# A change to a kernel

A Trainium2 kernel in raw Bass. Each change is traced through the code before it is run; then its result is given, and at the end why.

## The inputs

From the reference program:

~~~python
D_MODEL = 1024
BATCH = 1
SEQ = 512
DEPTH = 2
GRID_W = 64
CTX_LEN = 256
EPS = 1e-6
RET_HEADS = 8
RET_DV = D_MODEL // RET_HEADS
RET_DK = RET_DV // 2
RET_CHUNK = 128
ROPE_BASE = 10000.0
CONF_WIDTH = D_MODEL // 2
CONF_TAPS = 31
HY_WIDTH = D_MODEL // 2
HY_ORDER = 2
HY_SHORT_TAPS = 3
HY_BANDS = 16
HY_EMB = 2 * HY_BANDS + 1
HY_HIDDEN = 64
HY_DECAY_SHORT_PCT = 0.3
HY_DECAY_LONG_PCT = 1.5
HY_DECAY_TARGET = 1e-2
PEER_HEADS = 8
PEER_NKEYS = 128
PEER_EXPERTS = PEER_NKEYS * PEER_NKEYS
PEER_DKEY = D_MODEL // PEER_HEADS
PEER_TOPK = 16
PEER_TOKEN_BLOCK = 128
N_BRANCH = 3
OFF_Q = 0
OFF_K = OFF_Q + RET_HEADS * RET_DK
OFF_V = OFF_K + RET_HEADS * RET_DK
OFF_G = OFF_V + RET_HEADS * RET_DV
OFF_CONF = OFF_G + RET_HEADS * RET_DV
OFF_HY = OFF_CONF + 2 * CONF_WIDTH
OFF_GATE = OFF_HY + (HY_ORDER + 1) * HY_WIDTH
IN_COLS = OFF_GATE + N_BRANCH * D_MODEL
kernel_name = "hybrid_retention_conformer_hyena_peer_dit"
~~~

The reference program's inputs, by name, type and shape:

~~~text
x: float32 [1, 512, 1024]
c: float32 [1, 1024]
ctx: float32 [1, 256, 1024]
c_ctx: float32 [1024]
ada_w: float32 [2, 1024, 6144]
ada_b: float32 [2, 6144]
norm1_g: float32 [2, 1024]
norm2_g: float32 [2, 1024]
w_in: float32 [2, 1024, 8704]
ret_decay_logit: float32 [2, 2, 8]
ret_gn_g: float32 [2, 1024]
w_br_ret: float32 [2, 1024, 1024]
conf_dw_w: float32 [2, 31, 512]
conf_dw_b: float32 [2, 512]
conf_ln_g: float32 [2, 512]
conf_ln_b: float32 [2, 512]
w_br_conf: float32 [2, 512, 1024]
hy_short_w: float32 [2, 3, 1536]
hy_short_b: float32 [2, 1536]
hy_w1: float32 [2, 33, 64]
hy_b1: float32 [2, 64]
hy_freq: float32 [2, 64]
hy_w2: float32 [2, 64, 64]
hy_b2: float32 [2, 64]
hy_w3: float32 [2, 64, 2048]
hy_b3: float32 [2, 2048]
hy_bias: float32 [2, 2, 512]
w_br_hy: float32 [2, 512, 1024]
w_out: float32 [2, 1024, 1024]
peer_wq: float32 [2, 1024, 1024]
peer_keys: float32 [2, 8, 2, 128, 64]
peer_u: float32 [2, 16384, 1024]
peer_v: float32 [2, 16384, 1024]
final_g: float32 [1024]
~~~

## The kernel

This version passes the check below. Parts that the changes do not touch are left out, as marked.

~~~python
import math
from contextlib import ExitStack
import numpy as np
import concourse.bass as bass
from concourse import mybir
F32 = mybir.dt.float32
U32 = mybir.dt.uint32
F32R = mybir.dt.float32r
BF16 = mybir.dt.bfloat16
ALU = mybir.AluOpType
ACT = mybir.ActivationFunctionType
AX = mybir.AxisListType
ds = bass.ds
P = 128
D = 1024
KC = D // P
SEQ, CTX = 512, 256
DEPTH = 2
# ... lines 19 to 38 left out
        self.sem = stack.enter_context(nc.semaphore(name))
        self.base = 0
    def at(self, n):
        return n + self.base
    def add(self, n):
        self.base += n
def build(nc, xT, cT, ctxT, final_g, ada, mix, peer_u, peer_uv, peer_rows, peer_v, par, hw1, hw2, hw3, keys, k_mats, k_rope,
          k_dec, k_decc, k_feat_x, k_feat_c, k_win_x, k_win_c, k_dft_x, k_dft_c, out):
    stack = ExitStack()
    with stack:
        M0 = -(-(14208 + NPAR + 265) // 8) * 8
# ... lines 50 to 55 left out
        ctx_rows_d = nc.dram_tensor("ctx_rows_scratch", (2, P, D), F32, kind="Internal").ap()
        ctx_ids_d = nc.dram_tensor("ctx_ids_scratch", (2, P, P), U32, kind="Internal").ap()
# ... lines 58 to 62 left out
        bank_free = new("bank_free")
# ... lines 64 to 89 left out
        ctx_in, ctx_free, ctx_gelu = new("ctx_slots_loaded"), new("ctx_rows_free"), new("ctx_gelu_ready")
# ... lines 91 to 97 left out
        def area(at, *shape):
            n = int(np.prod(shape))
            v = flat(at, n)
            if len(shape) == 2:
                v = v.rearrange("p (a b) -> p a b", b=shape[1])
            if len(shape) == 3:
                v = v.rearrange("p (a b c) -> p a b c", b=shape[1], c=shape[2])
            return v
# ... lines 106 to 142 left out
        def v_block(l, i):
            return peer_uv[l * NK * P + i * P:l * NK * P + (i + 1) * P, D:2 * D]
# ... lines 145 to 149 left out
        def load_ahead(eng, n):
            at, j = place[0] + 4, 0
            ahead = order[at:at + n]
            while j < len(ahead):
                kind, l, first = ahead[j]
                whole = 4
                while ahead[j + whole - 1:j + whole + 1][1:] == [(kind, l, first + whole)]:
                    whole += 4
                if kind != "peer" and whole > 4:
                    with eng.Fori(0, whole // 4) as i:
                        for k in range(4):
                            eng.wait_ge(blocks_done.sem, blocks_done.at(4 * i + (j + k + 1)))
                            eng.dma_start(ring[:, k, :], tables[kind][l, ds(4 * i + (first + k), 1)].rearrange("o p n -> p (o n)"))\
# ... lines 163 to 168 left out
        def streamed(n, products):
            place[0] += n
            blocks_done.add(n)
            bank_free.add(products)
            for k in range(4):
                loaded[k].add(16 * n // 4)
        def pe_linear(pe, first, n, act, T):
            with pe.Fori(0, n // 4) as i:
                for k in range(4):
                    pe.wait_ge(loaded[k].sem, loaded[k].at(16 * i + (4 * first + 16)))
                    pe.wait_ge(bank_free.sem, bank_free.at(4 * i + (first + k + 1)))
# ... lines 180 to 186 left out
        def pe_products(pe, out, lhs, rhs, first, last):
            for j, (x, y) in enumerate(((0, 0), (0, 1), (1, 0))):
                done = pe.matmul(out, lhs[x], rhs[y], start=first and j == 0, stop=last and j == 2)
# ... lines 190 to 228 left out
        def pe_split_block(pe, hi2, first, n0, j, k, x, T):
            pe.wait_ge(block_lo.sem, block_lo.at(j + (n0 + k + 1)))
            pe.wait_ge(bank_free.sem, bank_free.at(j + (first + k + 1)))
            for kc in range(KC):
                c = slice(kc * P, (kc + 1) * P)
                last = pe_products(pe, ps[:, k, 0:T], (hi2[:, k % 2, c], ring_lo[:, k, c]),
                                   (x[0][:, kc, :], x[1][:, kc, :]), kc == 0, kc == KC - 1)
            last.then_inc(blocks_done.sem, 1)
        def pe_split_linear(pe, hi2, first, n0, n, x, T):
            with pe.Fori(0, n // 4) as i:
                for k in range(4):
                    pe_split_block(pe, hi2, first, n0, 4 * i, k, x, T)
        def pe_linear_after_norm(pe, hi2, n, x, T):
            for j in range(2, n):
                pe_split_block(pe, hi2, 0, 0, 4 * (j // 4), j % 4, x, T)
        ctx_weight = area(M0 + 38312, P)
        ctx_id = area(M0 + 38160, P).bitcast(U32)
        ctx_gate = area(M0 + 38032, P)
        ctx_h = area(M0 + 37008, D)
        ctx_out = area(8192, D)
        def gather_ctx(pool, table, bufs, first, end, freed=0):
            for q in range(end - first):
                if q >= len(bufs):
                    pool.wait_ge(ctx_free.sem, ctx_free.at(freed + q - len(bufs) + 1))
                pool.indirect_dma_start(bufs[q % len(bufs)], None, table,
                                        bass.IndirectOffsetOnAxis(ap=ctx_id[:, first + q:first + q + 1], axis=0))\
                    .then_inc(ctx_rows_in[q % len(bufs)].sem, 16)
        def rows_landed(dve, bufs, start, q, before):
            k = (q - start) % len(bufs)
# ... lines 258 to 267 stand in the diff
                dve.drain()
                dve.scalar_tensor_tensor(ctx_out, x, ctx_weight[:, q:q + 1], ctx_out, ALU.mult, ALU.add).then_inc(ctx_free.sem, 1)
        def shares(total, parts, first=0):
            at = [first + total * n // parts for n in range(parts + 1)]
            return list(zip(at, at[1:]))
        def counted_ctx(bufs, n):
            for k in range(len(bufs)):
                ctx_rows_in[k].add(16 * len(range(k, n, len(bufs))))
            ctx_free.add(n)
        filter_in = [new("filter_weights_loaded"), new("filter_window_loaded"), new("filter_dft_loaded")]
        def load_filter_weights(sp, l):
            at = M0 + 33920
            sp.dma_start(area(at, HID)[0:EMB, :], hw1[l]).then_inc(filter_in[0].sem, 16)
            sp.dma_start(area(at + 64, HID)[0:HID, :], hw2[l]).then_inc(filter_in[0].sem, 16)
            sp.dma_start(area(at + 128, 2048)[0:HID + 1, :], hw3[l]).then_inc(filter_in[0].sem, 16)
        def load_filter_features(sp, s):
            T = T_OF[s]
            k_feat = k_feat_x if s == "X" else k_feat_c
            sp.dma_start(area(M0 + 36096 + (512 if s == "C" else 0), T)[0:EMB, :], k_feat).then_inc(filter_in[0].sem, 16)
        def load_filter_tables(sp, s):
            nt = T_OF[s] // P
            k_win, k_dft = (k_win_x, k_dft_x) if s == "X" else (k_win_c, k_dft_c)
            sp.dma_start(area(M0 + 4224, nt * 1024), k_win).then_inc(filter_in[1].sem, 16)
            sp.dma_start(area(M0 + 16512, nt * T_OF[s]), k_dft[0]).then_inc(filter_in[2].sem, 16)
        with nc.Block() as block:
# ... lines 293 to 307 left out
            def _(act):
                act.wait_ge(consts_in.sem, consts_in.at(80))
                act.activation(cs_sig, cs, ACT.Sigmoid).then_inc(act_a.sem, 1)
            @block.vector
            def _(dve):
                dve.memset(eps, EPS)
                dve.memset(lt[:, 0, :], 0.0).then_inc(bank_free.sem, 4)
                dve.wait_ge(act_a.sem, act_a.at(1))
                dve.tensor_tensor(cs, cs, cs_sig, ALU.mult)
# ... lines 317 to 355 left out
                def _(sp):
                    load_ahead(sp, 48)
                @block.tensor
                def _(pe):
                    with pe.Fori(0, 4) as i:
                        pe_ada(pe, 3 * i)
                @block.scalar
                def _(act):
                    with act.Fori(0, 4) as i:
                        act_ada(act, 3 * i)
                @block.vector
                def _(dve):
                    dve_ada(dve)
# ... lines 369 to 372 left out
                def _(sp):
                    sp.dma_start(pars, par[l]).then_inc(consts_in.sem, 16)
                @block.scalar
                def _(act):
                    act.wait_ge(dve_a.sem, dve_a.at(1))
                    act.activation(lt[:, 1, :], lt[:, 0, :], ACT.Exp).then_inc(act_a.sem, 1)
# ... lines 379 to 444 left out
                def _(sp):
                    if l == 0 and s == "X":
                        load_filter_tables(sp, s)
                    sp.wait_ge(spectrum_made.sem, spectrum_made.at(2 * nt))
                    for o in range(2):
                        sp.dma_start(spec_d[SEG[s], o, :, 0:nt * 1024], flat(a + 3072 + nt * 1024 * o, nt * 1024))\
                          .then_inc(store_done.sem, 16)
                    sp.wait_ge(store_done.sem, store_done.at(32))
# ... lines 453 to 589 left out
                def _(pe):
                    for kc in range(KC):
                        pe.wait_ge(act_a.sem, act_a.at(kc + 1))
                        last = pe.matmul(ps[:, 7, 0:T], mean_d, dst[:, kc, :], start=kc == 0, stop=kc == KC - 1)
                    last.then_inc(pe_a.sem, 1)
                @block.vector
                def _(dve):
                    dve.wait_ge(root_ready.sem, root_ready.at(1))
                    dve.reciprocal(rs, rs)
                    dve.drain()
                    for kc in range(KC):
                        dve.tensor_tensor(dst[:, kc, :], res[s][:, kc, :], rs, ALU.mult).then_inc(dve_a.sem, 1)
# ... lines 602 to 667 left out
            m = {"T": T, "nt": T // P}
            b = M0
            m["u"] = area(b, 8, T)
            m["qk"] = area(b + 4096, 8 * T)
            m["merged"] = area(b + 4096, 8, T)
            m["v"] = area(b + 8192, m["nt"], 1024)
            m["fwd"] = area(b + 8192, m["nt"], 2, T // 2)
            m["k_dft"] = k_dft_x if s == "X" else k_dft_c
            m["g"] = area(b + 12288, 8 * T)
            m["cp"] = area(b + 16384, 4, T + 2 * HALF)
            m["hc"] = area(b + 18552, 4, T)
            m["hp"] = area(b + 20600, 12, T + 2)
            m["hp_flat"] = flat(b + 20600, 6168)
            m["rest"] = r = b + 26768
            m["ret"] = b + 18552
            m["project_split"] = (split_tensor("pu_hi" + s, r, KC, T), split_tensor("pu_lo" + s, r + 4096, KC, T),
                                  split_tensor("p_ring_hi" + s, r + 8192, 2, 1024))
            m["merge_split"] = (split_tensor("mu_hi" + s, b + 8192, KC, T), split_tensor("mu_lo" + s, b + 12288, KC, T),
                                split_tensor("m_ring_hi" + s, b + 16384, 2, 1024))
            m["branch_split"] = (split_tensor("hc_hi" + s, r + 2048, 4, T), split_tensor("hc_lo" + s, b + 20600, 4, T),
                                 split_tensor("z_hi" + s, r + 4096, 4, T), split_tensor("z_lo" + s, b + 22648, 4, T))
            return m
        both = {s: places(s) for s in ("C", "X")}
        r = both["X"]["rest"]
# ... lines 692 to 697 stand in the diff
            total = 44 if full else 12
            off = 0 if full else 4
            tmp = area(m["ret"], 4, T)
            qk, v, g = m["qk"], m["v"], m["g"]
            u_hi, u_lo, hi2 = m["project_split"]
            head_sum = lt[:, 3:5, 0:nt]
            bufs = [area(M0 + 20600 + 1024 * k, D) for k in range(6)]
            late = [area(m["ret"] + 1024 * k, D) for k in range(2)]
# ... lines 706 to 714 stand in the diff
                    if beside:
                        sp.dma_start(ctx_id, ctx_ids_d[1]).then_inc(ctx_in.sem, 16)
                        if beside == "adds":
                            sp.dma_start(ctx_gate, ctx_gates_d[1]).then_inc(ctx_in.sem, 16)
                        else:
                            sp.dma_start(ctx_h, ctx_rows_d[1]).then_inc(ctx_in.sem, 16)
                    load_ahead(sp, total)
                if beside:
                    @block.gpsimd
# ... lines 724 to 731 stand in the diff
                    with pe.Fori(0, 2) as i:
                        for k in range(4):
                            pe.wait_ge(loaded[k].sem, loaded[k].at(16 * i + (4 * n_qk + 16)))
                            pe.wait_ge(bank_free.sem, bank_free.at(4 * i + (n_qk + k + 1)))
                            for tt in range(nt):
                                for kc in range(KC):
                                    last = pe.matmul(ps[:, k, tt * P:(tt + 1) * P], m["u"][:, kc, tt * P:(tt + 1) * P],
                                                     ring[:, k, kc * P:(kc + 1) * P], start=kc == 0, stop=kc == KC - 1)
                            last.then_inc(blocks_done.sem, 1)
                    if full:
                        pe_split_linear(pe, hi2, 16, 8, 28, (u_hi, u_lo), T)
                @block.scalar
                def _(act):
                    def rounder(first, n0):
                        return lambda j, k: act_round_block(act, hi2, j + first, n0, k)
                    def sigmoid(first):
                        def finish(i, k):
                            act.wait_ge(blocks_done.sem, blocks_done.at(4 * i + (first + k + 1)))
                            act.wait_ge(bank_free.sem, bank_free.at(4 * i + (first + k + 1)))
                            act.activation(tmp[:, k, :], ps[:, k, 0:T], ACT.Sigmoid).then_inc(gate_ready.sem, 1)
                        return finish
                    def nothing(i, k):
                        pass
                    if beside == "adds":
                        act.activation(ctx_weight, ctx_weight, ACT.Gelu_apprx_tanh).then_inc(ctx_gelu.sem, 1)
# ... lines 757 to 763 left out
                def _(dve):
                    def rest(n0):
                        return lambda j, k: dve_rest_block(dve, hi2, j + n0, k)
                    def keep_qk(i, k):
                        dve.wait_ge(blocks_done.sem, blocks_done.at(4 * i + (k + 1)))
                        dve.tensor_copy(qk[:, ds(4 * T * i + (off + k) * T, T)], ps[:, k, 0:T]).then_inc(bank_free.sem, 1)
                    def keep_v(i, k):
# ... lines 771 to 774 left out
                        dve.scalar_tensor_tensor(v[:, :, ds(4 * P * i + k * P, P)], head_sum[:, k % 2].unsqueeze(2).broadcast_to([P, nt, P]),
                                                 -1.0 / DV, x, ALU.mult, ALU.add).then_inc(bank_free.sem, 1)
                    def keep_g(i, k):
                        dve.wait_ge(gate_ready.sem, gate_ready.at(4 * i + (k + 1)))
                        dve.tensor_tensor(g[:, ds(4 * T * i + k * T, T)], ps[:, k, 0:T], tmp[:, k, :], ALU.mult)\
                           .then_inc(bank_free.sem, 1)
                    cp_flat = m["cp"].rearrange("p a b -> p (a b)")
                    cstep = T + 2 * HALF
                    def keep_glu(i, k):
                        if k % 2:
                            dve.wait_ge(gate_ready.sem, gate_ready.at(2 * i + (8 + (k + 1) // 2)))
                            dve.tensor_tensor(cp_flat[:, ds(2 * cstep * i + (k // 2) * cstep + HALF, T)],
                                              ps[:, k - 1, 0:T], tmp[:, k, :], ALU.mult).then_inc(bank_free.sem, 2)
                    hp_flat = m["hp"].rearrange("p a b -> p (a b)")
                    hstep = T + 2
                    def with_ctx(keep, first):
                        def finish(i, k):
                            keep(i, k)
                            at, end = parts_of[first + 4 * i + k]
                            work = ctx_adds if beside == "adds" else ctx_dots
                            if first < 32:
                                work(dve, bufs, 0, at, end)
                            else:
                                work(dve, late, EARLY, at, end, bufs)
                        return finish if beside else keep
                    def keep_hp(i, k):
                        dve.wait_ge(blocks_done.sem, blocks_done.at(4 * i + (32 + k + 1)))
                        dve.tensor_copy(hp_flat[:, ds(4 * hstep * i + k * hstep + 1, T)], ps[:, k, 0:T]).then_inc(bank_free.sem, 1)
                    if beside:
                        dve.wait_ge(ctx_in.sem, ctx_in.at(32))
                    if beside == "adds":
                        dve.memset(ctx_out, 0.0)
                        dve.wait_ge(ctx_gelu.sem, ctx_gelu.at(1))
                        dve.tensor_tensor(ctx_weight, ctx_weight, ctx_gate, ALU.mult)
                        dve.drain()
                    skewed_after_norm(n_qk, rest(0), with_ctx(keep_qk, 0))
                    if beside:
# ... lines 812 to 817 left out
                    if full:
                        dve.memset(m["cp"][:, :, 0:HALF], 0.0)
                        dve.memset(m["cp"][:, :, HALF + T:], 0.0)
                        skewed(dve, 8, rest(8), with_ctx(keep_g, 16), False, True, beside)
                        skewed(dve, 8, rest(16), with_ctx(keep_glu, 24), True, True, beside)
# ... lines 823 to 825 left out
                        skewed(dve, 12, rest(24), with_ctx(keep_hp, 32), True, False, beside)
# ... lines 827 to 832 left out
            if beside:
                ctx_in.add(32)
                counted_ctx(bufs, EARLY)
                counted_ctx(late, LATE)
            if beside == "adds":
# ... lines 838 to 847 left out
                def _(sp):
                    sp.dma_start(cos, k_rope[0]).then_inc(consts_in.sem, 16)
                    sp.dma_start(sin, k_rope[1]).then_inc(consts_in.sem, 16)
                @block.tensor
                def _(pe):
                    for n in range(8):
                        if n >= 2:
                            pe.wait_ge(dve_a.sem, dve_a.at(n - 1))
                        pe.matmul(ps[:, n % 2, :], rotate, qk[:, n * 512:(n + 1) * 512], start=True, stop=True)\
                          .then_inc(pe_a.sem, 1)
                @block.vector
                def _(dve):
                    dve.wait_ge(consts_in.sem, consts_in.at(32))
                    for n in range(8):
                        x = qk[:, n * 512:(n + 1) * 512]
                        dve.wait_ge(pe_a.sem, pe_a.at(n + 1))
                        dve.tensor_tensor(t[:, n % 2, :], ps[:, n % 2, :], sin, ALU.mult).then_inc(dve_a.sem, 1)
                        dve.tensor_tensor(x, x, cos, ALU.mult)
                        dve.drain()
                        dve.tensor_tensor(x, x, t[:, n % 2, :], ALU.add)
# ... lines 868 to 870 left out
        def stage_retention(s, m):
# ... lines 872 to 902 left out
            with nc.Block() as block:
                @block.sync
                def _(sp):
                    sp.dma_start(lag, k_dec).then_inc(consts_in.sem, 16)
                    sp.dma_start(decc.rearrange("p a b -> p (a b)"), k_decc).then_inc(consts_in.sem, 16)
# ... lines 908 to 1016 left out
                def _(dve):
                    def make_exponents(c, h):
                        head = 2 * c + h
                        dve.wait_ge(back_ready.sem, back_ready.at(head + 1))
                        table = tables[c % 2][h]
                        dve.scalar_tensor_tensor(table, lag, lg[:, head:head + 1], table, ALU.mult, ALU.min).then_inc(exponents.sem, 1)
# ... lines 1023 to 1099 left out
        def stage_conformer(s, m):
# ... lines 1101 to 1113 left out
            with nc.Block() as block:
                @block.sync
                def _(sp):
                    sp.dma_start(m["fwd"].rearrange("p a b c -> p (a b c)"), m["k_dft"][0]).then_inc(consts_in.sem, 16)
                    load_ahead(sp, 16)
                @block.tensor
                def _(pe):
                    def merge_block(i, k):
                        pe.wait_ge(loaded[k].sem, loaded[k].at(16 * i + 16))
                        pe.wait_ge(bank_free.sem, bank_free.at(4 * i + (k + 1)))
# ... lines 1124 to 1144 left out
                def _(act):
                    def gate(i, k):
                        act.wait_ge(blocks_done.sem, blocks_done.at(4 * i + (k + 1)))
                        act.wait_ge(bank_free.sem, bank_free.at(4 * i + (k + 1)))
# ... lines 1149 to 1165 left out
                def _(dve):
                    def merge(i, k):
                        dve.wait_ge(blocks_done.sem, blocks_done.at(4 * i + (k + 1)))
                        dve.wait_ge(gate_ready.sem, gate_ready.at(2 * i + (k + 1) // 2))
                        dve.tensor_tensor(mg[:, ds(2 * T * i + (k // 2) * T, T)], ps[:, k, 0:T], tmp[:, k - 1, :], ALU.mult)\
                           .then_inc(bank_free.sem, 2)
                    def taps(first, n):
                        for tap in range(n):
                            dve.drain()
                            for c in range(CT4):
                                dve.scalar_tensor_tensor(hc[:, c, :], cp_flat[:, ds(first + (tap + c * step), T)],
                                                         w[:, ds(first + (tap + c * TAPS), 1)], hc[:, c, :], ALU.mult, ALU.add)
# ... lines 1178 to 1215 left out
        def stage_hyena(s, m):
# ... lines 1217 to 1257 left out
                def _(sp):
                    sp.dma_start(m["hp_flat"][:, 0:nt * 1024], spec_d[SEG[s], 0, :, 0:nt * 1024]).then_inc(gates_in[0].sem, 16)
                    sp.dma_start(inv.rearrange("p a b c -> p (a b c)"), k_dft[1]).then_inc(consts_in.sem, 16)
                    sp.dma_start(spec[1][0], spec_d[SEG[s], 1, :, 0:2048]).then_inc(gates_in[1].sem, 16)
                    if ne > 1:
                        sp.wait_ge(spectrum_read.sem, spectrum_read.at(1))
                        sp.dma_start(spec[1][1], spec_d[SEG[s], 1, :, 2048:4096]).then_inc(gates_in[0].sem, 16)
# ... lines 1265 to 1353 left out
                            at = 2 * (u % 2) + c
                            dve.wait_ge(pe_c.sem, pe_c.at(2 * u + c + 1))
                            zc = z[:, at, :]
                            pairs = zc.rearrange("p (m q) -> p m q", q=2)
                            dve.scalar_tensor_tensor(pairs, pairs, bias[:, 4 * o + at:4 * o + at + 1],
                                                     ps[:, 2 + c, 0:T].rearrange("p (q m) -> p m q", q=2), ALU.mult, ALU.add)
                            dve.drain()
                            dve.tensor_tensor(zc, zc, hs[:, 4 * o + 4 + at, :], ALU.mult).then_inc(hyena_out.sem, 1)
                    for u in range(4):
                        combine(u, 0)
                        if u > 0:
                            finish(u - 1)
                        if ne > 1:
                            combine(u, 1)
                    finish(3)
            consts_in.add(16)
            gates_in[0].add(16 * ne)
            gates_in[1].add(16)
            pe_a.add(4)
            pe_b.add(4 * ne)
            pe_c.add(8)
            act_a.add(4)
            odd_out.add(4 * ne)
            spectrum_read.add(ne - 1)
# ... lines 1378 to 1395 stand in the diff
                        k, c, kind = n % 4, n // 3, n % 3
                        pe.wait_ge(block_lo.sem, block_lo.at(12 * i + (n + 1)))
                        w = (hi2[:, k % 2, :], ring_lo[:, k, :])
                        def product(bank, x, first):
                            for j in range(len(x[0])):
                                at = slice((first + j) * P, (first + j + 1) * P)
                                last = pe_products(pe, ps[:, bank, 0:T], [v[:, at] for v in w], [v[j] for v in x],
                                                   j == 0, j == len(x[0]) - 1)
                            return last
                        def chunks(hi, lo):
                            return [[v[:, j, :] for j in range(v.shape[1])] for v in (hi, lo)]
                        if kind < 2:
                            pe.wait_ge(bank_free.sem, bank_free.at(12 * i + (3 * c + 1)))
                            last = product(2 * (c % 2) + kind, chunks(u_hi, u_lo), 0)
                        else:
                            if c == 0 and n == 2:
                                pe.wait_ge(dve_a.sem, dve_a.at(3))
                            product(4 + 2 * (c % 2), chunks(hc_hi, hc_lo), 0)
                            last = product(5 + 2 * (c % 2), chunks(z_hi, z_lo), 4)
                        last.then_inc(blocks_done.sem, 1)
                    pe.wait_ge(dve_a.sem, dve_a.at(1))
                    with pe.Fori(0, 2) as i:
                        for n in range(12):
                            merge_block(i, n)
# ... lines 1420 to 1423 left out
                            c, kind = n // 3, n % 3
                            act.wait_ge(blocks_done.sem, blocks_done.at(12 * i + (n + 1)))
                            act.activation(tmp[:, 2 * (c % 2) + kind, :], ps[:, 2 * (c % 2) + kind, 0:T], ACT.Sigmoid)\
                               .then_inc(gate_ready.sem, 1)
                    act_round(act, m["u"], u_hi)
                    act_round_block(act, hi2, 0, 0, 0)
                    act_round(act, m["hc"], hc_hi)
                    act_round(act, z, z_hi)
                    for i in range(2):
                        for n in range(12):
                            if 12 * i + n < 23:
                                act_round_block(act, hi2, 12 * i, 0, n + 1)
                            gate(i, n)
                @block.vector
                def _(dve):
                    def merge(i, c):
                        dve.wait_ge(gate_ready.sem, gate_ready.at(8 * i + (2 * c + 2)))
                        dve.wait_ge(blocks_done.sem, blocks_done.at(12 * i + (3 * c + 3)))
                        for r in range(2):
                            dve.tensor_tensor(part[:, 2 * (c % 2) + r, :], ps[:, 4 + 2 * (c % 2) + r, 0:T], tmp[:, 2 * (c % 2) + r, :], ALU.mult)
                        dve.drain()
                        dve.tensor_tensor(part[:, 2 * (c % 2), :], part[:, 2 * (c % 2), :], part[:, 2 * (c % 2) + 1, :], ALU.add)
                        dve.drain()
                        x = mg[:, ds(4 * T * i + c * T, T)]
# ... lines 1448 to 1453 stand in the diff
                        for n in range(12):
                            if 12 * i + n < 23:
# ... lines 1456 to 1461 stand in the diff
            block_hi.add(24)
            block_lo.add(24)
            streamed(24, 24)
        def stage_linear(s, x, split, evacuate, after_norm=False):
            T = T_OF[s]
            x_hi, x_lo, hi2 = split
            with nc.Block() as block:
                @block.sync
                def _(sp):
                    load_ahead(sp, 8)
                @block.tensor
                def _(pe):
                    if after_norm:
                        pe_linear_after_norm(pe, hi2, 8, (x_hi, x_lo), T)
                    else:
                        pe.wait_ge(dve_a.sem, dve_a.at(1))
                        pe_split_linear(pe, hi2, 0, 0, 8, (x_hi, x_lo), T)
                @block.scalar
                def _(act):
                    if after_norm:
                        skewed_after_norm(8, lambda j, k: act_round_block(act, hi2, j, 0, k), lambda i, k: None)
                        return
                    act_round(act, x, x_hi)
                    skewed(act, 8, lambda j, k: act_round_block(act, hi2, j, 0, k), lambda i, k: None, False, False)
                @block.vector
                def _(dve):
                    def keep(i, k):
                        dve.wait_ge(blocks_done.sem, blocks_done.at(4 * i + (k + 1)))
                        evacuate(dve, i, k).then_inc(bank_free.sem, 1)
                    if after_norm:
                        skewed_after_norm(8, lambda j, k: dve_rest_block(dve, hi2, j, k), keep)
                        return
                    dve_rest(dve, x, x_hi, x_lo, 0)
                    skewed(dve, 8, lambda j, k: dve_rest_block(dve, hi2, j, k), keep, False, False)
# ... lines 1496 to 1498 left out
            block_hi.add(8)
            block_lo.add(8)
            streamed(8, 8)
        mod_flat = mod.rearrange("p a b -> p (a b)")
        def stage_out(s, m):
            T = T_OF[s]
            def add(dve, i, k):
                x = res_flat[s][:, ds(4 * T * i + k * T, T)]
                gate = mod_flat[:, ds(8 * i + (2 * (16 + k) + SEG[s]), 1)]
                return dve.scalar_tensor_tensor(x, ps[:, k, 0:T], gate, x, ALU.mult, ALU.add)
            stage_linear(s, m["merged"], m["merge_split"], add)
        def mixer(l, s):
            m = both[s]
            beside = None if s == "C" else "dots" if l < DEPTH - 1 else "adds"
            stage_norm_split(s, 0, m["u"], area(M0 + 8192, T_OF[s]), area(M0 + 8704, KC, T_OF[s]), m["project_split"])
            stage_project(s, m, True, beside)
            if beside == "adds":
                stage_merge_ctx()
                stage_norm_split("C", 0, late_ctx["u"], area(late_ctx["rest"], CTX), area(M0 + 18552, KC, CTX),
                                 late_ctx["project_split"])
                stage_project("C", late_ctx, False)
            if s == "X":
                stage_rope(m)
# ... lines 1522 to 1528 stand in the diff
        gate_half = [area(M0 + 12288 + 8192 * h, NK, 64) for h in range(2)]
        qp = area(M0 + 28672, 8 * SEQ)
        keys_sb = area(M0 + 32768, 8, 256)
        small = M0 + 34816
        DENSE = 3
        TD = DENSE * P
        GATHERED = {0: [("X", 3), ("C", 0)], 1: [("X", 3)]}
        row_id = [area(7808 + 128 * g, P).bitcast(U32) for g in range(2)]
        gate_in = area(M0 + 38144, P)
        ctx_ids = [area(M0 + 128 * t, P).bitcast(U32) for t in range(2)]
        ctx_gates = [area(M0 + 256 + 128 * t, P) for t in range(2)]
        ctx_turned = area(M0 + 1024, 2, D)
        def slot_gate(l):
            g = len(GATHERED[l])
            return area(M0 + 37888, P, g)
        def stage_select(l, s, with_ada):
            T = T_OF[s]
            dense = DENSE if s == "X" else 0
            gathered = [3] if s == "X" else [0, 1]
            nt = dense + len(gathered)
            CHUNKS = 32
            top = area(small + 1024, 8, 2, TOPK)
            top_i = area(small + 1280, 8, 2, TOPK)
# ... lines 1552 to 1576 left out
            with nc.Block() as block:
                @block.sync
                def _(sp):
# ... lines 1580 to 1584 left out
                    def load(n, first, end):
                        for k in range(first, end):
# ... lines 1587 to 1695 left out
                def _(dve):
                    def hots(t, first, end):
                        if t < 0 or t >= dense:
                            return
                        if t == dense - 1:
                            first, end = (min(CHUNKS, -(-3 * n // 2)) for n in (first, end))
                        for n in range(first, end):
# ... lines 1703 to 1850 left out
        h_rows = [area(M0 + 18176 + 1024 * g, D) for g in range(2)]
        o_rows = [area(M0 + 21248 + 1024 * g, D) for g in range(2)]
        slot_a, slot_g, slot_w = (area(M0 + 25344 + 16 * n, 16) for n in range(3))
        zeros = area(M0 + 25472, 512)
        rows = [area(M0 + 2048 * q, 2 * D) for q in range(6)]
        dense_rows = [area(M0 + 1024 * q, D) for q in range(DENSE)]
# ... lines 1857 to 1860 left out
        def stage_park():
            x = ht["C"]
            with nc.Block() as block:
                @block.tensor
                def _(pe):
                    for t in range(2):
                        for kc in range(KC):
                            last = pe.transpose(ps[:, 2 * t + kc // 4, (kc % 4) * P:(kc % 4 + 1) * P], x[:, kc, P * t:P * t + P], ident)
                        last.then_inc(pe_a.sem, 1)
                @block.scalar
                def _(act):
                    for t in range(2):
                        act.wait_ge(pe_a.sem, pe_a.at(t + 1))
                        act.activation(ctx_turned[:, t, :], ps[:, 2 * t:2 * t + 2, :].rearrange("p a b -> p (a b)"), ACT.Copy)\
                           .then_inc(act_a.sem, 1)
                @block.sync
                def _(sp):
                    for t in range(2):
                        sp.dma_start(ctx_ids_d[t], ctx_ids[t]).then_inc(store_done.sem, 16)
                        sp.dma_start(ctx_gates_d[t], ctx_gates[t]).then_inc(store_done.sem, 16)
                    for t in range(2):
                        sp.wait_ge(act_a.sem, act_a.at(t + 1))
                        sp.dma_start(ctx_rows_d[t], ctx_turned[:, t, :]).then_inc(store_done.sem, 16)
                    sp.wait_ge(store_done.sem, store_done.at(96))
# ... lines 1885 to 1887 left out
        def stage_split(l):
            two = len(GATHERED[l]) == 2
            with nc.Block() as block:
                if two:
                    @block.sync
                    def _(sp):
                        sp.dma_start(row_id[1], ctx_ids_d[0]).then_inc(ctx_in.sem, 16)
                        sp.dma_start(gate_in, ctx_gates_d[0]).then_inc(ctx_in.sem, 16)
                        for half in range(2):
                            sp.wait_ge(gate_stored[half].sem, gate_stored[half].at(0))
                        sp.dma_start(h_rows[1], ctx_rows_d[0]).then_inc(ctx_in.sem, 16)
                        sp.wait_ge(ctx_in.sem, ctx_in.at(48))
                @block.scalar
                def _(act):
                    for kc in range(KC):
                        act.activation(h_hi[:, kc, :], ht["X"][:, kc, 0:TD], ACT.Copy).then_inc(act_a.sem, 1)
                    for half in range(2):
                        act.wait_ge(gate_stored[half].sem, gate_stored[half].at(0))
                    act.wait_ge(pe_a.sem, pe_a.at(1))
                    act.activation(h_rows[0], ps[:, 0:2, :].rearrange("p a b -> p (a b)"), ACT.Copy)
                @block.tensor
                def _(pe):
                    for kc in range(KC):
                        last = pe.transpose(ps[:, kc // 4, (kc % 4) * P:(kc % 4 + 1) * P], ht["X"][:, kc, TD:SEQ], ident)
                    last.then_inc(pe_a.sem, 1)
                @block.vector
                def _(dve):
                    for half in range(2):
                        dve.wait_ge(gate_stored[half].sem, gate_stored[half].at(0))
                    dve.memset(zeros, 0.0)
                    for g in range(len(GATHERED[l])):
                        dve.memset(o_rows[g], 0.0)
                    if two:
                        dve.wait_ge(ctx_in.sem, ctx_in.at(48))
                        dve.tensor_copy(slot_gate(l)[:, :, 1], gate_in)
                    for kc in range(KC):
                        dve.wait_ge(act_a.sem, act_a.at(kc + 1))
                        dve.tensor_tensor(h_lo[:, kc, :], ht["X"][:, kc, 0:TD], h_hi[:, kc, :].bitcast(F32), ALU.subtract)
            act_a.add(KC)
            pe_a.add(1)
            if two:
                ctx_in.add(48)
        def stage_experts(l):
# ... lines 1931 to 1947 left out
            with nc.Block() as block:
                @block.sync
                def _(sp):
# ... lines 1951 to 1953 left out
                    def step(b, k):
                        if at_most(b, k, NK - 3):
                            load_u(b, k + 3)
                        if past(b, k, 1) and at_most(b, k, NK - 1):
                            sp.wait_ge(o_done.sem, o_done.at(b + k))
                            sp.dma_start(ring[:, 2 + (k + 1) % 2, :], peer_uv[ds((b + (l * NK + k + 1)) * P, P), D:2 * D])\
# ... lines 1960 to 1980 left out
                def _(pool):
                    for q in range(NK * G):
                        if q >= NBUF:
                            pool.wait_ge(rows_free.sem, rows_free.at(q - NBUF + 1))
                        pool.indirect_dma_start(rows[q % NBUF], None, peer_uv,
                                                bass.IndirectOffsetOnAxis(ap=row_id[q % G][:, q // G:q // G + 1], axis=0))\
                            .then_inc(rows_in[q % NBUF].sem, 16)
                @block.tensor
                def _(pe):
# ... lines 1990 to 1998 left out
                    def outputs(b, k, end):
                        pe.wait_ge(v_split.sem, v_split.at(b + (k + 1)))
                        pe.wait_ge(w_ready.sem, w_ready.at(b + (k + 1)))
                        for q in range(DENSE):
                            t = slice(q * P, (q + 1) * P)
                            for half in range(2):
                                c = slice(half * 512, half * 512 + 512)
                                last = pe_products(pe, ps[:, 2 * q + half, :], (w_hi[:, k % 2, t], w_lo[:, k % 2, t]),
                                                   (v_ring_hi[:, k % 2, c], ring_lo[:, 2 + k % 2, c]), False, end)
# ... lines 2008 to 2056 left out
                def _(dve):
# ... lines 2058 to 2078 left out
                    def dots(b, k):
                        for g in range(G):
# ... lines 2081 to 2083 left out
                            last = dve.tensor_tensor_reduce(rows[row_of(k, g)][:, 0:D], rows[row_of(k, g)][:, 0:D], h_rows[g], 1.0, 0.0, ALU.mult, ALU.add,
                                                            slot_a[:, G * k + g:G * k + g + 1])
                        last.then_inc(dots_ready.sem, 1)
                    def add_rows(b, k):
# ... lines 2088 to 2092 left out
                        for g in range(G):
                            dve.scalar_tensor_tensor(o_rows[g], rows[row_of(k, g)][:, D:2 * D], slot_w[:, G * k + g:G * k + g + 1],
                                                     o_rows[g], ALU.mult, ALU.add).then_inc(rows_free.sem, 1)
                    def step(b, k):
                        if at_most(b, k, NK - 1):
                            weigh(b, k + 1)
                        dots(b, k)
# ... lines 2100 to 2130 left out
                    def _(sp):
                        load_filter_weights(sp, l + 1)
                        load_filter_features(sp, "X")
                        load_filter_tables(sp, "X")
                @block.scalar
                def _(act):
                    for q in range(DENSE):
                        act.activation(dense_rows[q], ps[:, 2 * q:2 * q + 2, :].rearrange("p a b -> p (a b)"), ACT.Copy)\
                           .then_inc(act_a.sem, 1)
                @block.tensor
                def _(pe):
                    pe.wait_ge(act_a.sem, act_a.at(DENSE))
                    for n, (s, tiles) in enumerate(parts):
                        for kc in range(KC):
                            if n > 0:
                                pe.wait_ge(dve_a.sem, dve_a.at(KC * (n - 1) + kc + 1))
                            for t, x in enumerate(tiles):
                                last = pe.transpose(ps[:, kc, t * P:(t + 1) * P], x[:, kc * P:(kc + 1) * P], ident)
                            last.then_inc(pe_a.sem, 1)
                @block.vector
                def _(dve):
                    for n, (s, tiles) in enumerate(parts):
                        for kc in range(KC):
                            dve.wait_ge(pe_a.sem, pe_a.at(KC * n + kc + 1))
                            x = res[s][:, kc, 0:P * len(tiles)]
                            dve.scalar_tensor_tensor(x, ps[:, kc, 0:P * len(tiles)], mod[:, 40 + kc, SEG[s]:SEG[s] + 1], x,
                                                     ALU.mult, ALU.add).then_inc(dve_a.sem, 1)
                    if l < DEPTH - 1:
                        dve.tensor_copy(late_gate, mod[:, 40:48, SEG["C"]])
# ... lines 2160 to 2165 left out
                def _(pe):
                    for kc in range(KC):
                        pe.transpose(ps[:, kc, 0:P], ctx_out[:, kc * P:(kc + 1) * P], ident).then_inc(pe_a.sem, 1)
                @block.vector
                def _(dve):
                    for kc in range(KC):
                        dve.wait_ge(pe_a.sem, pe_a.at(kc + 1))
                        x = res["C"][:, kc, P:CTX]
                        dve.scalar_tensor_tensor(x, ps[:, kc, 0:P], late_gate[:, kc:kc + 1], x, ALU.mult, ALU.add)
# ... lines 2175 to 2204 left out
            def _(sp):
                sp.dma_start(out, m["u"].rearrange("p a b -> p (a b)")).then_inc(store_done.sem, 16)
                sp.wait_ge(store_done.sem, store_done.at(16))
# ... lines 2208 to 2216 left out
def _constants():
# ... lines 2218 to 2223 left out
    mats[:, 2], mats[:, 3], mats[:, 4], mats[:, 5] = 1.0 / D, 1.0 / CW, 1.0 / DV, 1.0
# ... lines 2225 to 2254 left out
def kernel(x, c, ctx, c_ctx, ada_w, ada_b, norm1_g, norm2_g, w_in, ret_decay_logit, ret_gn_g, w_br_ret, conf_dw_w,
# ... lines 2256 to 2291 left out
    arrays = {
# ... lines 2293 to 2295 left out
        "peer_u": A(peer_u).reshape(DEPTH, NK, P, KC, P).transpose(0, 1, 4, 3, 2).reshape(DEPTH, NK, P, D),
        "peer_uv": np.concatenate([A(peer_u), A(peer_v)], 2).reshape(DEPTH * NK * P, 2 * D),
        "peer_rows": A(peer_u).reshape(DEPTH * NK * P, D), "peer_v": A(peer_v).reshape(DEPTH * NK * P, D), "par": np.stack(par),
# ... lines 2299 to 2312 left out
    return np.ascontiguousarray(got.reshape(P, KC, SEQ).transpose(2, 1, 0).reshape(1, SEQ, D))
~~~

## The check

Each version is built for the chip and then run in the instruction-level simulator with its race detector on. The run must end, and the outputs must be finite and agree with the reference within bounds. A version can fail by a data race, a semaphore race, a deadlock, NaN or inf, wrong values, a read of memory that it has not written, or a refusal by the build. The simulator fills memory that was never written with NaN and refuses most reads of bytes that still belong to an earlier tile.

## Change 1, to the kernel above

~~~diff
--- before.py
+++ after.py
@@ -258,10 +258,10 @@
             turns = (q - start) // len(bufs) + 1 + len(range(k, start, len(before or bufs)))
             dve.wait_ge(ctx_rows_in[k].sem, ctx_rows_in[k].at(16 * turns))
             return bufs[k]
-        def ctx_dots(dve, bufs, start, first, end, before=None):
+        def ctx_dots(dve, bufs, start, first, end, before=None, h=ctx_h):
             for q in range(first, end):
                 x = rows_landed(dve, bufs, start, q, before)
-                dve.tensor_tensor_reduce(x, x, ctx_h, 1.0, 0.0, ALU.mult, ALU.add, ctx_weight[:, q:q + 1]).then_inc(ctx_free.sem, 1)
+                dve.tensor_tensor_reduce(x, x, h, 1.0, 0.0, ALU.mult, ALU.add, ctx_weight[:, q:q + 1]).then_inc(ctx_free.sem, 1)
         def ctx_adds(dve, bufs, start, first, end, before=None):
             for q in range(first, end):
                 x = rows_landed(dve, bufs, start, q, before)
@@ -692,6 +692,7 @@
         late_ctx = dict(both["C"], u=area(r, 8, CTX), qk=area(r + 8192, 8 * CTX), rest=r + 10240, v=area(M0 + 18552, 2, 1024),
                         project_split=(split_tensor("pu_hi_late", r + 2048, KC, CTX), split_tensor("pu_lo_late", r + 4096, KC, CTX),
                                        split_tensor("p_ring_hi_late", r + 6144, 2, 1024)))
+        PROJECT_DOTS = 80
         def stage_project(s, m, full, beside=None):
             T, nt = m["T"], m["nt"]
             n_qk = 8 if full else 4
@@ -706,9 +707,12 @@
             if beside == "adds":
                 late = [area(6144, D), area(7168, D)] + late
             table = peer_v if beside == "adds" else peer_rows
-            LATE = 30 if beside == "adds" else 14
-            EARLY = P - LATE
-            parts_of = shares(24, 8) + shares(40, 8, 24) + shares(24, 8, 64) + shares(EARLY - 88, 8, 88) + shares(LATE, 12, EARLY)
+            LATE = 30 if beside == "adds" else 0
+            EARLY = P - LATE if beside == "adds" else PROJECT_DOTS
+            if beside == "adds":
+                parts_of = shares(24, 8) + shares(40, 8, 24) + shares(24, 8, 64) + shares(EARLY - 88, 8, 88) + shares(LATE, 12, EARLY)
+            else:
+                parts_of = shares(20, 8) + shares(40, 8, 20) + shares(PROJECT_DOTS - 60, 16, 60) + 12 * [(0, 0)]
             with nc.Block() as block:
                 @block.sync
                 def _(sp):
@@ -724,8 +728,9 @@
                     def _(pool):
                         pool.wait_ge(ctx_in.sem, ctx_in.at(32))
                         gather_ctx(pool, table, bufs, 0, EARLY)
-                        pool.wait_ge(bank_free.sem, bank_free.at(32 + (5 if beside == "adds" else 4)))
-                        gather_ctx(pool, table, late, EARLY, P, EARLY)
+                        if LATE:
+                            pool.wait_ge(bank_free.sem, bank_free.at(32 + 5))
+                            gather_ctx(pool, table, late, EARLY, P, EARLY)
                 @block.tensor
                 def _(pe):
                     pe_linear_after_norm(pe, hi2, n_qk, (u_hi, u_lo), T)
@@ -1378,18 +1383,29 @@
             dve_b.add(4 * ne)
             dve_c.add(4)
             hyena_out.add(8)
-        def stage_merge_others(s, m):
+        def stage_merge_others(s, m, beside=False):
             T = m["T"]
             z = area(m["rest"], 12, T)[:, 0:4, :]
             tmp = area(m["rest"] + 6144, 4, T)
             part = area(m["rest"] + 8192, 4, T)
             mg = m["merged"].rearrange("p a t -> p (a t)")
             u_hi, u_lo, hi2 = m["merge_split"]
+            bufs = [area(6144, D), area(7168, D), area(M0 + 24696, D), area(M0 + 25720, D)]
+            late_h = area(8192, D)
+            dots_of = shares(P - PROJECT_DOTS, 24, PROJECT_DOTS)
             hc_hi, hc_lo, z_hi, z_lo = m["branch_split"]
             with nc.Block() as block:
                 @block.sync
                 def _(sp):
+                    if beside:
+                        sp.dma_start(ctx_id, ctx_ids_d[1]).then_inc(ctx_in.sem, 16)
+                        sp.dma_start(late_h, ctx_rows_d[1]).then_inc(ctx_in.sem, 16)
                     load_ahead(sp, 24)
+                if beside:
+                    @block.gpsimd
+                    def _(pool):
+                        pool.wait_ge(ctx_in.sem, ctx_in.at(32))
+                        gather_ctx(pool, peer_rows, bufs, PROJECT_DOTS, P)
                 @block.tensor
                 def _(pe):
                     def merge_block(i, n):
@@ -1448,6 +1464,8 @@
                         dve.tensor_tensor(x, x, part[:, 2 * (c % 2), :], ALU.add).then_inc(bank_free.sem, 3)
                     dve_rest(dve, m["u"], u_hi, u_lo, 0)
                     dve_rest_block(dve, hi2, 0, 0)
+                    if beside:
+                        dve.wait_ge(ctx_in.sem, ctx_in.at(32))
                     dve_rest(dve, m["hc"], hc_hi, hc_lo, 8)
                     dve_rest(dve, z, z_hi, z_lo, 12)
                     for i in range(2):
@@ -1456,6 +1474,11 @@
                                 dve_rest_block(dve, hi2, 12 * i, n + 1)
                             if n % 3 == 2:
                                 merge(i, n // 3)
+                            if beside:
+                                ctx_dots(dve, bufs, PROJECT_DOTS, *dots_of[12 * i + n], h=late_h)
+            if beside:
+                ctx_in.add(32)
+                counted_ctx(bufs, P - PROJECT_DOTS)
             gate_ready.add(16)
             act_a.add(16)
             dve_a.add(3)
@@ -1522,7 +1545,7 @@
             stage_retention(s, m)
             stage_conformer(s, m)
             stage_hyena(s, m)
-            stage_merge_others(s, m)
+            stage_merge_others(s, m, beside == "dots")
             stage_out(s, m)
         TOK = SEQ + CTX
         ht = {"X": area(M0, KC, SEQ), "C": area(M0 + 4096, KC, CTX)}
~~~

### Trace

**Step 1. The hunks in order.**
- `ctx_dots` gains `h=ctx_h`, which becomes the second operand of `tensor_tensor_reduce`. The semaphore `ctx_free` and the output column of `ctx_weight` stay.
- `PROJECT_DOTS = 80` is a new constant.
- In `stage_project`, dots mode now has `LATE = 0` and `EARLY = 80`, and `parts_of` is rebuilt. Adds mode keeps 30 and 98.
- The pool stream of `stage_project` runs the late gather, and its `bank_free` wait, only under `if LATE`.
- `stage_merge_others` gains `beside`, four `bufs` (6144, 7168, M0+24696, M0+25720), `late_h` at 8192 and `dots_of`. It also gains two loads on `ctx_in`, a gpsimd stream with 48 gathers on `ctx_rows_in[0..3]` and `ctx_free`, a vector wait, dots per block, and the counters after the block.
- `mixer` passes `beside == "dots"`.

**Step 2. `h=ctx_h`.** The default is evaluated at the `def`. `ctx_h = area(M0 + 37008, D)` stands above it, so the name exists. The project call `work(dve, bufs, 0, at, end)` still reads `ctx_h`, which SP loads from `ctx_rows_d[1]` before `dve.wait_ge(ctx_in.sem, ctx_in.at(32))`. This hunk is sound.

**Step 3. The project schedule in dots mode.** Does the index into `parts_of` stay in range? 8 + 8 + 16 + 12 = 44 entries, and the largest index is 32 + 11 = 43. The shares run 0..20, 20..60 and 60..80, so each row is met once. For `first >= 32` the call is `work(dve, late, EARLY, 0, 0, bufs)`, an empty loop.

First row, q = 0: k = 0 and turns = 0 + 1 + len(range(0, 0, 6)) = 1, a wait for 16. A middle row, q = 40: k = 4, turns = 7, a wait for 112; the pool's seventh gather into slot 4 is q = 40. The last, q = 79: k = 1, turns = 14, a wait for 224, and slot 1 receives len(range(1, 80, 6)) = 14 gathers. Pool at q = 79 waits `ctx_free.at(74)`, which the dot of row 73 supplies. All the counts meet.

**Step 4. The removed late gather.** Does any wait go unfed? Only the late rows waited for it, and there are none in dots mode. `counted_ctx(late, 0)` adds 16·len(range(k, 0, 2)) = 0 and `ctx_free.add(0)`. After the block, `counted_ctx(bufs, 80)` has moved the base of slots 0 and 1 by 16·14 = 224, of slots 2 to 5 by 16·13 = 208, and of `ctx_free` by 80. Those equal the increments actually made, so every later `at()` starts from the true value of the semaphore.

**Step 5. The addresses in the merge.** With `rest` = M0+26768: z takes M0+26768..28816, `hc_hi` M0+28816..30864, `z_hi` up to M0+32912, `tmp` up to M0+34960 and `part` up to M0+37008. `hc_lo` is M0+20600..22648 and `z_lo` M0+22648..24696. The last two buffers take M0+24696..26744, between `z_lo` and z, on the tail of the hp area that the conformer and hyena stages used. None of these overlap. `ctx_id` at M0+38160 and `ctx_weight` at M0+38312 lie past `part`.

For 6144..9216 the layout lines are left out. Adds mode of the project uses the same three areas (`late` and `ctx_out`) while `ring` streams, so the ring is not shown to lie there. What else may live there in layer 0 cannot be told from the printed lines.

**Step 6. The new loads and `ctx_in`.** SP issues two loads of 16 each, and both pool and vector wait for 32 over the base that the project advanced by 32. The Trainium skill's page on DMA says that only the full count means that the data has landed; both waits ask for the sum of both loads, so neither can pass early. The indirect gather is issued from gpsimd, which that page allows. `ctx_in.add(32)` follows the block. This is closed.

**Step 7. The gathers in the merge.** `gather_ctx(pool, peer_rows, bufs, PROJECT_DOTS, P)` runs q = 0..47 and reads `ctx_id[:, 80 + q]` into `bufs[q % 4]`, then increments `ctx_rows_in[q % 4]` by 16. At q = 0..3 there is no wait, so each of slots 0..3 rises by 16. At q = 4 it stops on `ctx_free.at(0 + 4 - 4 + 1)` = base + 1, which needs one dot.

**Step 8. The dots in the merge.** `dots_of = shares(48, 24, 80)` gives two rows per block: (80, 82) at i = 0, n = 0, and (126, 128) at the end. The call is `ctx_dots(dve, bufs, PROJECT_DOTS, *dots_of[12 * i + n], h=late_h)`, with `start` = 80 and `before` = None.

What does `rows_landed` wait for at q = 80? k = (80 − 80) % 4 = 0. Then `turns = (q - start) // len(bufs) + 1 + len(range(k, start, len(before or bufs)))` = 0 + 1 + len(range(0, 80, 4)) = 21. The wait is `ctx_rows_in[0].at(336)`, that is, base + 336.

Could the 20 extra turns be the 80 earlier gathers? That term fits adds mode, where the early gathers belong to the same block and the base has not moved. Here Step 4 shows that `counted_ctx(bufs, EARLY)` has already put them in the base, at 14 turns for slot 0, so the term counts them a second time.

What can slot 0 reach? From Step 7 it stands at base + 16 when pool stops at q = 4. Pool needs a `ctx_free` increment; only the vector's dots give one, and the vector sits at base + 336. Even all 48 gathers would give slot 0 only 12·16 = 192, still below 336. No other printed increment of `ctx_rows_in` falls in this block.

**Step 9. The rest of the stage.** At that point the vector has run `dve_rest_block` for n = 1 and not yet `merge(0, 0)`, which comes at n = 2. The `bank_free` increments of 3 never come, so the tensor and scalar streams also run dry and the block does not end. The trailing `counted_ctx(bufs, 48)` adds 16·12 per slot and 48 to `ctx_free`, which matches the gathers but not the waits.

**Step 10. Weighing.** The over-counted wait is certain on every schedule, at the first dot of the layer 0 X merge. A clash at 6144..9216 is only possible, and the deciding lines are unseen. The operands look legal, so nothing printed should stop the build. The forecast is a hang: vector waits on `ctx_rows_in[0]` for base + 336, and gpsimd waits on `ctx_free` for base + 1.

Verdict before the run: it deadlocks (chance of passing: 3 in 100).

### Result

The version deadlocked.

~~~text
DeadlockException: Deadlock detected!
simulate(): machine quiescent with 17 timeline(s) still parked — deadlock:
  core 0 I-26135: parked on SemWait { wait: SyncWait { sync_type: semaphore, id: 104, ant_name: Some("blocks_done"), wait_mode: sem_ge_reg, wait_value: None, wait_reg: Some("SP_tmp_8632") }, receive_overhead_ns: 0 }
  core 0 I-8671: parked on SemWait { wait: SyncWait { sync_type: semaphore, id: 163, ant_name: Some("ctx_rows_free"), wait_mode: sem_ge_imm, wait_value: Some(81), wait_reg: None }, receive_overhead_ns: 8 }
  core 0 I-8916: parked on SemWait { wait: SyncWait { sync_type: semaphore, id: 137, ant_name: Some("block_split"), wait_mode: sem_ge_reg, wait_value: None, wait_reg: Some("PE_tmp_8913") }, receive_overhead_ns: 12 }
  core 0 I-9234: parked on SemWait { wait: SyncWait { sync_type: semaphore, id: 104, ant_name: Some("blocks_done"), wait_mode: sem_ge_imm, wait_value: Some(211), wait_reg: None }, receive_overhead_ns: 8 }
  core 0 I-9360: parked on SemWait { wait: SyncWait { sync_type: semaphore, id: 165, ant_name: Some("ctx_rows_loaded_0"), wait_mode: sem_ge_imm, wait_value: Some(560), wait_reg: None }, receive_overhead_ns: 7 }
[cut]
~~~

## Trying a fix

Step 8 found this: `ctx_rows_loaded_0` waits for 560 = 224 + 336, and `ctx_rows_free` for 81 = 80 + 1. The repair must count earlier turns only when `before` names buffers of the same block. Placed in `rows_landed`, it leaves slots and weight columns unchanged. The message is cut.

~~~diff
--- before.py
+++ after.py
@@ -256,5 +256,5 @@
         def rows_landed(dve, bufs, start, q, before):
             k = (q - start) % len(bufs)
-            turns = (q - start) // len(bufs) + 1 + len(range(k, start, len(before or bufs)))
+            turns = (q - start) // len(bufs) + 1 + (len(range(k, start, len(before))) if before else 0)
             dve.wait_ge(ctx_rows_in[k].sem, ctx_rows_in[k].at(16 * turns))
             return bufs[k]
~~~

Row 80 now waits for 224 + 16 = 240, and row 127 for twelve turns, 224 + 192 = 416 on slot 3's own base of 208, thus 400. Project calls keep their counts: `start` is 0 or `before` is given. The deadlock should go. The remaining risk is data living at 6144..9216 in layer 0, whose layout is left out; this moderately lowers the chance. Chance of passing: 66 in 100.

The patched version passed the check.

The run confirms that the deadlock is gone and that the bounds hold; the patched version was not run on a chip. The patch cures the fault and gives up nothing of the change. The forecast's "224 + 16 = 240, and row 127 for twelve turns, 224 + 192 = 416 on slot 3's own base of 208" mixes two slots: 416 is row 124's wait on slot 0, and row 127 waits for 208 + 192 = 400. The risk at 6144..9216 was a guess at left-out lines.

## Why change 1 failed

A wait written with `at()` may count only turns that the base does not yet hold. Both halves of the double count stand in the code: `rows_landed` adds the turns below `start`, and `counted_ctx` had already moved the base past the project's gathers. Before the change, late rows came with `before` in the same block, with the base unmoved, and early rows had `start` = 0. A chip would hang too: the Trainium skill's page on debugging hangs lists unsatisfiable semaphore waits as a cause.

The trace in hindsight. Steps 4, 7 and 8 decided the case, and they hold. Step 9 is right that the tensor and scalar streams stall, but its reason, the missing `bank_free` increments, is false for the first stop. The vector has made only rests 0 and 1, so at n = 2 the tensor stream already stops at `pe.wait_ge(block_lo.sem, block_lo.at(12 * i + (n + 1)))`. The message shows a wait parked on `block_split` with a PE register (I-8916), which is likely this one; the line that names that semaphore is left out.

Step 5 rested on left-out layout lines for 6144..9216 and said so. The patched version keeps those areas, so the check found no clash there in the simulator; that settles nothing about a chip.

To carry over. When a helper that counts earlier gathers on a semaphore is reused in a later block with a nonzero start row, check whether those gathers are already in the semaphore's base, and compare the first wait with what the gathers can add before they need a freed slot.
